# Windowed attention and pooling block with modulation, gates and layer norm

A Trainium2 kernel in Tile, and a series of changes to it. Each change is traced through the code, then its result is given.

`head` loads the first 1024 tokens, computes the adaptive shift and scale columns in `mod`, and splits the modulated blocks into high and low float32r parts held in the `sets` tiles. Projections run as quads, block products over sums and differences of 512-column blocks, and `ring` walks groups of quads tick by tick while `hooks` attach loads, splits and folds to chosen ticks. `attention` forms negated scores on the tensor engine, takes a row minimum that includes the negated sink in `nsink`, and gates its results; the later phases project, mix and normalise rows. Work issued back to back through `Ordered` keeps program order on its engine, and other ordering follows, among other things, from recorded tile accesses and from slots per tag. Each pool gives a tag a fixed number of slots, and a tile waits at its first write until one is free.

## The inputs

The reference program's inputs, by name, type and shape:

~~~text
x: float32 [1, 2048, 1024]
c: float32 [1, 1024]
rel_bias: float32 [32, 16]
w_ada: float32 [1, 1024, 3072]
b_ada: float32 [1, 3072]
w_in: float32 [1, 1024, 6400]
sinks: float32 [1, 16]
w_pool_mix: float32 [1, 4, 256, 256]
pool_scale: float32 [1, 1024]
w_attn_proj: float32 [1, 1024, 1024]
w_pool_proj: float32 [1, 1024, 1024]
w_out: float32 [1, 1024, 1024]
ln_gain: float32 [1, 1024]
ln_bias: float32 [1, 1024]
~~~

## The kernel

This version passes the check below. Parts that the changes do not touch are left out, as marked.

~~~python
import math
from contextlib import ExitStack
import numpy as np
import concourse.bass as bass
import concourse.tile as tile
from concourse import mybir
from concourse.masks import make_identity
from concourse._compat import with_exitstack
F32 = mybir.dt.float32
F32R = mybir.dt.float32r
AF = mybir.ActivationFunctionType
ALU = mybir.AluOpType
PSUM = bass.MemoryType.PSUM
DRAM = bass.MemoryType.DRAM
P = 128
D = 1024
S = 2048
KT = D // P
CH = 512
NCH = S // CH
NB = CH // P
HEADS = 16
HD = 64
WIN = 128
BUCKETS = 32
MAX_DIST = 128
BIG = 1.0e30
ALPHA = 2.0 ** 0.25
EPS = 1e-5
POOL_W = (2, 4, 8, 16)
ET = 384
TQ, TK, TV, TAG, TPG, TMA, TMP = 0, 8, 9, 10, 18, 26, 34
def buckets():
    dist = np.arange(WIN)
    exact = BUCKETS // 2
    d = np.maximum(dist, 1).astype(np.float32)
    large = exact + (
        np.log(d / np.float32(exact)) / np.float32(math.log(MAX_DIST / exact)) * np.float32(BUCKETS - exact)
    ).astype(np.int32)
    return np.where(dist < exact, dist, np.minimum(large, BUCKETS - 1))
class Ordered:
    def __init__(self, tc, engine):
        self.tc, self.engine = tc, engine
    def __getattr__(self, name):
        op = getattr(self.engine, name)
        return lambda *args, **kw: self.tc.keep_in_program_order(op(*args, **kw))
# ... lines 47 to 69 left out
):
    nc = tc.nc
    pe, act, dve, pool, sp = (Ordered(tc, e) for e in (nc.tensor, nc.scalar, nc.vector, nc.gpsimd, nc.sync))
    dp = ctx.enter_context(tc.tile_pool(name="dp", bufs=1, space=DRAM))
    cp = ctx.enter_context(tc.tile_pool(name="cp", bufs=1))
    ps = ctx.enter_context(tc.tile_pool(name="ps", bufs=1, space=PSUM))
    wp = ctx.enter_context(tc.tile_pool(name="wp", bufs=1))
    def set_tile(pl, n):
        return pl.tile([P, 4, 2, CH], F32R, tag=f"set_{n}", name=f"set_{n}")
    sets = {n: set_tile(cp, n) for n in ("B11", "T1", "T2", "B21")}
    ident = cp.tile([P, P], F32, name="ident")
    mod = cp.tile([P, 24], F32, name="mod")
    nsink = cp.tile([P, HEADS], F32, name="nsink")
    psc = cp.tile([P, KT], F32, name="psc")
    carry = cp.tile([P, KT, 16], F32, name="carry")
    fix = cp.tile([P, 4, 16], F32, name="fix")
    mhalf = cp.tile([P, 1], F32, name="mhalf")
    warm = cp.tile([P, 1], F32, name="warm")
    wmix_d = dp.tile([KT, P, 2, KT, P], F32, name="wmix_d")
    e_d = dp.tile([HEADS, ET], F32, name="e_d")
    e_rep = dp.tile([P, HEADS, ET], F32, name="e_rep")
    gate_d = dp.tile([KT, P], F32, name="gate_d")
    set_names = ("B11", "T1", "T2", "B21", "T3", "B22", "T4", "B12")
    def set_store(name):
        return {n: dp.tile([2, P, 2, CH], F32, name=f"{name}_{n}") for n in set_names}
    def split_store(name):
        return {n: dp.tile([4, P, 2, CH], F32, name=f"{name}_{n}_split") for n in set_names}
    b12_d = dp.tile([2, P, 2, CH], F32, name="b12_d")
# ... lines 98 to 102 left out
    gates_d = {n: dp.tile([2, KT, 2, P, CH], F32, name=f"{n}_d") for n in ("ag", "pg", "ma", "mp")}
    y_d = dp.tile([S // P, P, KT, P], F32, name="y_d")
    def as32(ap):
        return ap.bitcast(F32)
    def low(engine, dst, src, hi):
        engine.tensor_tensor(dst, src, as32(hi), ALU.subtract)
    def mm(*args, **kw):
        pe.matmul(*args, **kw)
    def mm3(acc, whi, wlo, uhi, ulo, start, stop, **kw):
        mm(acc, whi, uhi, start=start, stop=False, **kw)
        mm(acc, whi, ulo, start=False, stop=False, **kw)
        mm(acc, wlo, uhi, start=False, stop=stop, **kw)
    def bank(tag="mm"):
        return ps.tile([P, CH], F32, tag=tag, bufs={"mm": 4, "lg": 2, "pt": 1, "pv": 1}[tag], name=tag)
    class Pools:
        def __init__(self, name, **bufs):
            self.name, self.bufs = name, bufs
        def __enter__(self):
            self.stack = ExitStack()
            self.t = self.stack.enter_context(tc.tile_pool(name=self.name, bufs=1, reuse_waits="tile"))
            return self
        def __exit__(self, *e):
            self.stack.close()
        def weights(self):
            return wp.tile([P, 3, CH], F32, tag="W", bufs=2, name="W")
        def last(self, own):
            return (self.t if own else wp).tile([P, CH], F32, tag="A22", bufs=2, name="A22")
        def split(self):
            return wp.tile([P, D], F32R, tag="wset", bufs=4, name="w_set")
        def spare(self, dt=F32):
            return self.t.tile([P, D], dt, tag="spare", bufs=self.bufs["spare"], name="spare")
        def c(self, name="c", dt=F32, tag="c"):
            return self.t.tile([P, CH], dt, tag=tag, bufs=self.bufs[tag], name=name)
        def p(self, name):
            return self.c(name, tag="p")
    def split_set(name, i, src, n=1, eng=None):
        a, d = eng or (nc.scalar, nc.vector)
        t = sets[name]
        dst = t[:, i : i + n]
        hi, lo = dst[:, :, 0, :], dst[:, :, 1, :]
        if n == 1:
            hi, lo = t[:, i, 0, :], t[:, i, 1, :]
        a.copy(hi, src)
        low(d, lo, src, hi)
    def build(ph, name, half, src):
        r = ph.spare()
        nc.sync.dma_start(r, src[half].rearrange("p a b -> p (a b)"))
        split_set(name, 2 * half, r.rearrange("p (a b) -> p a b", a=2), 2)
    def fill_set(name, half, src, eng=None):
        dst = as32(sets[name][:, 2 * half : 2 * half + 2])
        (eng or nc.sync).dma_start(dst, src[2 * half : 2 * half + 2].rearrange("i p h c -> p i h c"))
    def put(store, name, i, src):
        sp.dma_start(store[name][i // 2, :, i % 2, :], src)
    def kept_parts(ph, dst, src):
        t = []
        def split():
            t.extend(ph.c(n, F32R) for n in ("k_hi", "k_lo"))
            act.copy(t[0], src())
            low(dve, t[1], src(), t[0])
        def keep():
            for h in range(2):
                sp.dma_start(dst[:, h, :], as32(t[h]))
# ... lines 165 to 167 left out
        def x(r, c):
            return b[r][:, c * CH : (c + 1) * CH]
        def fetch():
            b.extend((ph.spare(), ph.spare()))
            for r in range(2):
                load(b[r], r)
        def sub(out, a, c):
            return lambda: pool.tensor_tensor(x(*out), x(*a), x(*c), ALU.subtract)
# ... lines 176 to 192 left out
        def fetch():
            r.append(ph.spare())
            sp.dma_start(r[0], ain_d[0][name][half].rearrange("p a b -> p (a b)"))
# ... lines 196 to 201 left out
        def __init__(self, srcs, consume):
            self.srcs, self.consume = srcs, consume
        def load(self, ph, own, q=nc.sync, e=nc.gpsimd):
            self.w, self.a22 = ph.weights(), ph.last(own)
            x = self.w
            q.dma_start(x[:, 2, :], self.srcs[1][:, 0:CH])
            q.dma_start(self.a22, self.srcs[1][:, CH:])
            q.dma_start(x[:, 0, :], self.srcs[0][:, 0:CH])
            if e is not None:
                self.sum1(e)
        def sum1(self, e):
            e.tensor_tensor(self.w[:, 1, :], self.w[:, 2, :], self.a22, ALU.add)
        def mid(self, q=nc.gpsimd, e=nc.gpsimd):
            x = self.w
            e.tensor_tensor(x[:, 1, :], x[:, 1, :], x[:, 0, :], ALU.subtract)
            e.tensor_tensor(x[:, 2, :], x[:, 0, :], x[:, 2, :], ALU.subtract)
            q.dma_start(x[:, 0, :], self.srcs[0][:, CH:])
        def late(self, e=nc.gpsimd):
            x = self.w
            e.tensor_tensor(x[:, 0, :], x[:, 0, :], x[:, 1, :], ALU.subtract)
        def first(self):
            return self.w[:, 0:2]
        def second(self):
            return self.w[:, 0:2]
        def third(self):
            return self.w[:, 0:3:2]
    def halves(hi, lo):
        return [(hi[:, x * CH : (x + 1) * CH], lo[:, x * CH : (x + 1) * CH]) for x in range(2)]
    def by_two(t):
        return t.rearrange("p (a c) -> p a c", a=2)
    def pair_split(ph, raw, a=nc.scalar, d=nc.vector):
        hi, lo = ph.split(), ph.split()
        a.copy(by_two(hi), raw)
        low(d, by_two(lo), raw, by_two(hi))
        return halves(hi, lo)
    def half_split(ph, raw):
        s = ph.split()
        hi, lo = s[:, 0:CH], s[:, CH:]
        nc.scalar.copy(hi, raw)
        low(nc.vector, lo, raw, hi)
        return hi, lo
# ... lines 243 to 307 left out
    def defer(ticks, f):
        due.append((now[0] + ticks, len(due), f))
    def run_due(every=False):
        while due and (every or any(d[0] <= now[0] for d in due)):
            d = min(due, key=lambda d: d[:2])
            due.remove(d)
            d[2]()
    def ring(ph, groups, opened, hooks, nxt, after):
        pos = [0, 0]
        def tick():
            for f in hooks.get((pos[0], pos[1]), ()):
                f()
            for f in hooks.get((pos[0] - len(groups), pos[1]), ()):
                f()
            pos[1] += 1
            now[0] += 1
            run_due()
# ... lines 325 to 333 left out
        return result
    def steps(hooks, groups, start, todo):
        sizes = [5 * len(g) + 2 * len(n) for g, n in zip(groups, groups[1:] + [[]])]
        for offset, f in todo:
            gi, at = 0, int(start + offset)
            while at >= sizes[gi]:
                at -= sizes[gi]
                gi += 1
            hooks.setdefault((gi, at), []).append(f)
    PLAN = (
# ... lines 344 to 346 left out
    def set_half(ph, name, half, store):
        if store[name].shape[0] == 4:
            fill_set(name, half, store[name])
        else:
            build(ph, name, half, store[name])
    def planned(hooks, ph, store, last):
        for p, name, half in PLAN:
            if (p < 14) != last:
                continue
            key = (-1, p) if last else (0, p - 14)
            hooks.setdefault(key, []).append(lambda name=name, half=half: set_half(ph, name, half, store))
        return hooks
    def kv_quad(s):
        vts = []
        def consume(ph, mi, t, src):
            if mi == 0:
                take_k(s, t, src)
            else:
                vt = ph.c("vt")
                nc.scalar.copy(vt, src)
                vts.append((t, vt))
        def turn(i):
            if s > 0 and i == 0:
                nc.vector.tensor_copy(vv[:, 0], vv[:, 2 * NB])
            turn_v(*vts[i])
# ... lines 372 to 382 left out
    def wide(ph, i):
        return ph.t.tile([P, D], F32, tag=f"wide{i}", bufs=1, name=f"wide{i}")
    def attn_quad(s, m):
        def consume(ph, mi, t, src):
            k = m + mi
            g = ph.c("ga")
            nc.sync.dma_start(g, gates_d["ma"][s, k, t])
            if k not in ta:
                ta[k] = wide(ph, k)
            nc.vector.tensor_tensor(ta[k][:, t * CH : (t + 1) * CH], src, g, ALU.mult)
# ... lines 393 to 406 left out
    def load_z(ph, row):
        if row < S // P:
            zs[row] = [wide(ph, 2 + row % 6), 0]
            sp.dma_start(zs[row][0], xr[row * P : (row + 1) * P, :])
    def norm_row(ph, row, z):
        def small(name):
            return ph.t.tile([P, 1], F32, tag=name, bufs=2, name=name)
        total, mean, down, rs = (small(x) for x in ("total", "mean", "down", "rs"))
        def sums():
            act.activation(z, z, AF.Copy, accum_out=total)
        def squares():
            dve.tensor_scalar(mean, total, 1.0 / D, None, ALU.mult)
            dve.tensor_scalar(down, total, -1.0 / D, None, ALU.mult)
            act.activation(ph.spare(), z, AF.Square, bias=down, accum_out=rs)
        def power():
            dve.tensor_scalar(rs, rs, 1.0 / D, EPS, ALU.mult, ALU.add)
            pool.tensor_tensor(rs, rs, mhalf, ALU.pow)
            dve.scalar_tensor_tensor(z, z, mean, vec["gain"], ALU.subtract, ALU.mult)
        def scale():
            dve.scalar_tensor_tensor(z, z, rs, vec["lnb"], ALU.mult, ALU.add)
        def store():
            sp.dma_start(out[row * P : (row + 1) * P, :], z)
            defer(3, lambda: load_z(ph, row + 6))
# ... lines 430 to 432 left out
        def consume(ph, mi, n, src):
            z, n_done = zs[k + mi]
            zs[k + mi][1] += 1
            zn = z[:, n * CH : (n + 1) * CH]
            nc.vector.scalar_tensor_tensor(zn, zn, ALPHA, src, ALU.mult, ALU.add)
            if n_done:
                norm_row(ph, k + mi, z)
        return Quad(tuple(y_d[k + i].rearrange("p k q -> p (k q)") for i in range(2)), consume)
    def turn_v(t, vt):
        vtp = bank(("pt", "pv")[t]).rearrange("p (b a d) -> p b a d", b=NB, a=2)
        for b in range(NB):
            pe.transpose(vtp[:, b].rearrange("p a d -> p (a d)"), vt[:, b * P : (b + 1) * P], ident)
        dst = vv[:, 1 + NB * t : 1 + NB * (t + 1)]
        nc.scalar.copy(dst[:, :, :, 0:HD], vtp)
        for kv in range(2):
            low(nc.vector, dst[:, :, kv, HD:], vtp[:, :, kv, :], dst[:, :, kv, 0:HD])
# ... lines 449 to 458 left out
    def bias_rows(ph):
        rel = ph.t.tile([HEADS, BUCKETS], F32, tag="c", bufs=ph.bufs["c"], name="rel")
        nc.sync.dma_start(rel, relT)
        et = ph.t.tile([HEADS, ET], F32, tag="c", bufs=ph.bufs["c"], name="et")
# ... lines 463 to 475 left out
    def spread_bias(j):
        act.dma_start(e_rep[:, 2 * j : 2 * j + 2, :], e_d[2 * j : 2 * j + 2, :].partition_broadcast(P))
    def projection(us):
        acc = bank()
        def part(w, k0, k1):
            hi, lo = w
            for k in range(k0, k1):
                u = us[k // 4][:, k % 4]
                cols = slice(k * P, (k + 1) * P)
                mm3(acc, hi[:, cols], lo[:, cols], u[:, 0, :], u[:, 1, :], k == 0, k == KT - 1)
        return acc, part
    def moving_u():
        return (sets["B11"], sets["B21"]), (sets["T2"], sets["B22"])
# ... lines 489 to 499 left out
    def attention(ph, s, q0, nxt):
# ... lines 501 to 503 left out
        def ld(name, src):
            x = tp.tile([P, CH], F32, tag="ld", bufs=3, name=name)
            nc.sync.dma_start(x, src)
            return x
# ... lines 508 to 517 left out
        def take_q(acc):
            qs = tp.tile([P, 2, CH], F32R, tag="qs", bufs=3, name="qs")
# ... lines 520 to 522 left out
            for h in range(2):
                a, b = h * HD, (1 - h) * HD
                dve.scalar_tensor_tensor(
                    qs[b : b + HD, h, :], acc[a : a + HD, :], -0.125, as32(qs[a : a + HD, h, :]), ALU.mult, ALU.subtract
                )
            return qs
        def bias_tile(j):
            bt = tp.tile([P, 2, 2 * P], F32, tag="bt", bufs=2, name="bt")
            e_src = e_rep[:, 2 * j : 2 * j + 2, :]
            sp.dma_start(bt, bass.AP(e_src.tensor, e_src.offset + P - 1, [[HEADS * ET - 1, P], [ET, 2], [1, 2 * P]]))
            return bt
        def pool_sums(m, t, acc):
            g = m // 2
            w = POOL_W[g]
            vb = tp.tile([P, 16 + CH], F32, tag="vb", bufs=1, name="vb")
# ... lines 538 to 541 left out
            while k < w:
                nx = tp.tile([P, 16 + CH], F32, tag="nxt", bufs=3, name="nxt")
                lo_t = 16 - (w - 2 * k)
                pool.tensor_tensor(nx[:, lo_t:], cur[:, lo_t:], cur[:, lo_t - k : 16 + CH - k], ALU.add)
                cur, k = nx, 2 * k
            if s == 0 and t == 0:
                pool.tensor_tensor(cur[:, 16:32], cur[:, 16:32], fix[:, g, :], ALU.mult)
            return cur
        def pool_diff(m, cur, acc):
            pl = cur[:, 16:]
            dve.scalar_tensor_tensor(pl, pl, 1.0 / POOL_W[m // 2], acc, ALU.mult, ALU.subtract)
            return pl
        puts = []
        def later(*what):
            puts.append(what)
        kept = {}
        def finish(kind, store, m, t, src, gate):
            i, half = m // 2, m % 2
            x = kept[kind, half, t] = fresh.pop((kind, half, t), None) or stage(kind, half, t)
            pool.tensor_tensor(x, src, gate, ALU.mult)
            if (half, t) == (0, 0):
                later(store, "B11", i, x)
# ... lines 564 to 568 left out
            if (half, t) == (1, 0):
                later(store, "B21", i, x)
                return
            later(store, "B22", i, x)
            b11, t1, b21 = kept[kind, 0, 0], kept[kind, 0, 1], kept[kind, 1, 0]
            pool.tensor_tensor(t1, x, t1, ALU.subtract)
            later(store, "T2", i, t1)
            pool.tensor_tensor(b21, b21, t1, ALU.subtract)
            later(store, "T4", i, b21)
            pool.tensor_tensor(b11, t1, b11, ALU.subtract)
            later(store, "T3", i, b11)
        def score_mms(j, b, q, qs):
            k0 = P if s == 0 and b == 0 else 0
            lg = bank("lg").rearrange("p (h k) -> p h k", h=2)
            for h in range(2):
                for hl in range(2):
                    mm(
                        lg[:, h, k0:],
                        qs[:, h, q * P : (q + 1) * P],
# ... lines 588 to 592 left out
        def turn_mms(L, k0):
            pt = ps.tile([P, 2, 2, P], F32, tag="pt", bufs=1, name="pt")
            for hf in range(k0 // P, 2):
                for h in range(2):
                    pe.transpose(pt[:, hf, h, :], L[:, h, hf * P : (hf + 1) * P], ident)
            return pt
        def value_mms(j, b, k0, pth, ptl):
            pv = bank("pv")[:, 0 : 2 * P].rearrange("p (h q) -> p h q", h=2)
            todo = [(hf, x) for hf in range(k0 // P, 2) for x in (pth, ptl)]
            for n, (hf, x) in enumerate(todo):
                mm(pv, vv[:, b + hf, j // 4, :], x[:, hf], start=n == 0, stop=n == len(todo) - 1)
            return pv
        slots = []
# ... lines 606 to 609 left out
        N = KT * 2 * NB
        U = 2 * NB
        def stage(kind, half, t):
            return tp.tile([P, CH], F32, tag=f"{kind}{half}{t}", bufs=1, name=f"{kind}{half}{t}")
# ... lines 614 to 616 left out
        tiles = {0: fetch(*slots[0][:2])}
        parts, accs, sums = {}, {}, {}
        lgs, exps, Ls, pvs, outs, ags, pgs = {}, {}, {}, {}, {}, {}, {}
        opened = []
# ... lines 621 to 623 left out
        def early_hi(x, which):
            hi, lo = ph.split(), ph.split()
            pre[x, which] = hi, lo
            act.copy(by_two(hi), nxt_group[x].first())
        def early_lo(x, which):
            hi, lo = pre[x, which]
            low(dve, by_two(lo), nxt_group[x].first(), by_two(hi))
            if which:
                nxt_group[x].late()
        def pair(x, which):
            return halves(*pre[x, which])
        def fill_one(n):
            x = (n - 60) // 2 if n < 64 else (n - 64) // 2
            if n < 64:
                if n % 2 == 0:
                    opened.append([bank(), bank(), None, None])
                k = (n - 60) % 3 == 0
                product(opened[x][k], pair(x, 0)[k], "T1" if k else "B11", True)
            elif n % 2 == 0 and x < 2:
                opened[x][2:] = [bank("lg"), pair(x, 1)]
                product(opened[x][2], pair(x, 1)[1], "T2", True)
        for n in range(N + 5):
            j, t, b = n // U, n // NB % 2, n % NB
            if n < N:
                lgs[n] = score_mms(j, n % U, b, qs[j, t])
            pt = None
            if n - 2 in Ls:
                L, k0 = Ls.pop(n - 2)
# ... lines 652 to 655 left out
            if n - 3 in pvs:
                pv = pvs.pop(n - 3)
                jj, tt, bb = (n - 3) // U, (n - 3) // NB % 2, (n - 3) % NB
                if bb == 0:
                    outs[jj, tt] = tp.tile([P, CH], F32, tag="o", bufs=2, name="o")
                if bb == 1:
                    ags[jj, tt] = ld("ag", gates_d["ag"][s, jj, tt])
                o2 = tp.tile([HD, 2, P], F32, tag="o2", bufs=2, name="o2")
                act.copy(o2, pv[HD:])
                for h in range(2):
                    dve.tensor_tensor(
                        outs[jj, tt][h * HD : (h + 1) * HD, bb * P : (bb + 1) * P], pv[0:HD, h, :], o2[:, h, :], ALU.add
                    )
            if n - 1 in exps:
                E, e0, sm = exps[n - 1]
                act.activation(E[:, 0, e0:256], E[:, 0, e0:256], AF.Copy, scale=sm[:, 0:1])
            if pt is not None:
                h0 = k0 // P
                pth = tp.tile([P, 2, 2, P], F32R, tag="pth", bufs=2, name="pth")
                ptl = tp.tile([P, 2, 2, P], F32R, tag="ptl", bufs=2, name="ptl")
                act.copy(pth[:, h0:], pt[:, h0:])
            if n < N:
                lg, c0 = lgs.pop(n)
                L = tp.tile([P, 2, 260], F32, tag="L", bufs=3, name="L")
                nm = tp.tile([P, 2], F32, tag="nm", bufs=4, name="nm")
                sm = tp.tile([P, 2], F32, tag="sm", bufs=4, name="sm")
                act.copy(L[:, :, 256], nsink[:, 2 * j : 2 * j + 2])
                for h in range(2):
                    dve.tensor_tensor_reduce(
# ... lines 685 to 687 left out
                        1.0,
                        nsink[:, 2 * j + h : 2 * j + h + 1],
                        ALU.add,
                        ALU.min,
                        nm[:, h : h + 1],
# ... lines 693 to 701 left out
                exps[n] = (L, c0, sm)
            if pt is not None:
                low(dve, ptl[:, h0:], pt[:, h0:], pth[:, h0:])
            if n - 1 in exps:
                E, e0, sm = exps.pop(n - 1)
                dve.tensor_scalar(E[:, 1, e0:256], E[:, 1, e0:256], sm[:, 1:2], None, ALU.mult)
                Ls[n - 1] = (E, e0)
            i = n // 2
            if i < len(slots):
                kind, m, st = slots[i]
                if n % 2 == 0:
                    accs[kind, m, st], parts[i] = projection(us[st])
                parts[i](tiles[i // 2][1:], 4 * (n % 2), 4 * (n % 2) + 4)
            elif n >= 60:
                fill_one(n)
            if pt is not None:
                pvs[n - 2] = value_mms((n - 2) // U, (n - 2) % U, k0, pth, ptl)
            w = n // 4 + 1
            if n % 4 == 0 and 2 * w < len(slots):
                tiles[w] = fetch(*slots[2 * w][:2])
            if w in tiles and tiles[w][0] is not None:
                raw, hi, lo = tiles[w]
                if n % 4 == 1:
# ... lines 725 to 729 left out
            for st in range(2):
                if n % U == 6 + 2 * st - (U if st else 0) and (m := j + 1 - st) < KT and ("q", m, st) in accs:
                    qs[m, st] = take_q(accs.pop(("q", m, st)))
            for what in puts:
# ... lines 734 to 742 left out
            for st in range(2):
                if n % U == 3 + 2 * st and (j, st) in sums:
                    pgs[j, st] = ld("pg", gates_d["pg"][s, j, st])
                if n % U == ((4, 6 + (j + 1 < KT))[st]) and (j, st) in sums:
                    pl = pool_diff(j, sums.pop((j, st)), accs.pop(("mix", j, st)))
                    finish("p", pin_d[s], j, st, pl, pgs.pop((j, st)))
            for st in range(2):
                if n % U == 2 + 2 * st and ("mix", j, st) in accs:
                    sums[j, st] = pool_sums(j, st, accs["mix", j, st])
            for x in [x for x in outs if n == x[0] * U + x[1] * NB + NB + 2]:
                finish("a", ain_d[s], *x, outs.pop(x), ags.pop(x))
            if n in (26, 42):
                fill_set("T1", n // 42, nxt_store["T1"], sp)
            for start, name in ((57, "B11"), (58, "B21"), (59, "T2"), (61, "B22")):
                if n == start:
                    for half in range(2):
                        fill_set(name, half, nxt_store[name], sp)
            if n == 51:
                for q in nxt_group:
# ... lines 762 to 766 left out
    nc.vector.memset(mhalf, -0.5)
    nc.vector.memset(carry, 0.0)
    for g, w in enumerate(POOL_W):
        nc.vector.memset(fix[:, g, :], 1.0)
        for i in range(w - 1):
            nc.vector.memset(fix[:, g, i : i + 1], w / (i + 1.0))
    nc.scalar.activation(warm, mhalf, AF.Sigmoid)
    def fold_parts(ph, g):
        m, r, w = [], [], []
        def fetch(half):
            if half == 0:
                r.append(ph.c("mr"))
                sp.dma_start(r[0], mix[g])
            r.append(ph.spare())
            sp.dma_start(r[-1], wpt[g, half])
        def split(half):
            if half == 0:
                for n in ("mhi", "mlo"):
                    m.append(wp.tile([P, CH], F32R, tag="A22", bufs=2, name=n))
                act.copy(m[0], r[0])
                low(dve, m[1], r[0], m[0])
            w[:] = ph.split(), ph.split()
            act.copy(w[0], r[-1])
            low(dve, w[1], r[-1], w[0])
        def fold(half):
            mhi, mlo = m
            hi, lo = w
            for i in range(0, 4, 2):
                acc = bank("pt" if i else "pv").rearrange("p (e c) -> p e c", e=2)
                for e in range(2):
                    for ct in range(2):
                        a0 = ct * CH + (i + e) * P
                        cols = slice(ct * 256, (ct + 1) * 256)
                        mm3(acc[:, e], hi[:, a0 : a0 + P], lo[:, a0 : a0 + P], mhi[:, cols], mlo[:, cols], ct == 0, ct == 1)
                src = acc.rearrange("p e (m d) -> p e m d", m=2)
                st = [ph.c(n, F32R).rearrange("p (m e d) -> p m e d", m=2, e=2) for n in ("st_hi", "st_lo")]
                by = [x.rearrange("p m e d -> p e m d") for x in st]
                nc.scalar.copy(by[0], src)
                low(nc.vector, by[1], src, by[0])
                k = 4 * half + i
                for hl in range(2):
                    dst = wmix_d[2 * g : 2 * g + 2, :, hl, k : k + 2, :].rearrange("m p k d -> p m k d")
                    nc.gpsimd.dma_start(dst, as32(st[hl]))
        return (
            (0, lambda: fetch(0)),
            (1, lambda: split(0)),
            (2, lambda: (fold(0), fetch(1))),
            (3, lambda: split(1)),
            (4, lambda: fold(1)),
        )
    def modulate(u, k):
        dve.tensor_scalar(u, u, mod[:, 8 + k : 9 + k], mod[:, k : k + 1], ALU.mult, ALU.add)
    def gate_quads(s):
        kv, turn = kv_quad(s)
        quads = [kv]
        for name, base, kind in (("ag", TAG, "silu"), ("pg", TPG, "scaled"), ("ma", TMA, ""), ("mp", TMP, "")):
            for m in range(0, KT, 2):
                quads.append(gate_quad(s, name, base, m, kind))
        groups = [quads[i : i + 2] for i in range(0, 14, 2)] + [quads[14:15], quads[15:17]]
        return groups, turn
    def cols(t, n):
        return t[:, n * CH : (n + 1) * CH]
    def gate_modulation(ph, m, cb):
        wa = []
        def fetch():
            wa.append(ph.spare())
            sp.dma_start(wa[0], wada[m])
        def work():
            dve.tensor_tensor_reduce(
                wa[0], wa[0], cb, 1.0, mod[:, m : m + 1], ALU.mult, ALU.add, mod[:, m : m + 1]
            )
        return (0, fetch), (3, work)
    def head(ph):
        ct = ph.t.tile([P, KT], F32, tag="ct", bufs=1, name="ct")
        sg = ph.t.tile([P, KT], F32, tag="sg", bufs=1, name="sg")
        cb = ph.t.tile([P, D], F32, tag="cb", bufs=1, name="cb")
        big = kvp.tile([P, 4 * (P + 2 * CH)], F32, tag="kk", name="head_kk")
        small = kvp.tile([P, 2 * (2 * NB + 1) * P], F32, tag="vv", name="head_vv")
        early = [pl.tile([P, 4 * D], F32, tag=f"set_{n}", name=f"head_{n}") for n, pl in (("B22", cp), ("T3", ph.t), ("T4", ph.t))]
        places = [t[:, i * D : (i + 1) * D] for t in (*early, big) for i in range(4)]
        ws = [places[2 * k : 2 * k + 2] for k in range(KT)]
        late = [small[:, i * D : (i + 1) * D] for i in range(2)]
        sp.dma_start(ct, ccol)
        sp.dma_start(cb, c.partition_broadcast(P))
        act.dma_start(mod, bada)
        act.dma_start(psc, pscale)
        act.dma_start(nsink, sinks.partition_broadcast(P))
        act.activation(sg, ct, AF.Sigmoid)
        dve.tensor_tensor(ct, ct, sg, ALU.mult)
        act.activation(late[0], cb, AF.Sigmoid)
        dve.tensor_tensor(cb, cb, late[0], ALU.mult)
        dve.tensor_scalar(mod[:, KT:], mod[:, KT:], 1.0, None, ALU.add)
        xs, ts, sums, starts = {}, {}, {}, []
        def load(k):
            for w, m in zip(ws[k], (k, KT + k)):
                sp.dma_start(w, (wadat if m < KT else wada)[m])
            if k in (0, 1, 6, 7):
                t = ph.spare() if k < 2 else late[k - 6]
                xs[k] = cols(t, 0), cols(t, 1)
                sp.dma_start(t, xt[0, k])
                return
            if k < 4:
                xs[k] = [ph.c("x") for h in range(2)]
            else:
                xs[k] = [big[:, 4 * D :] if k == 5 else ph.c("x"), ph.last(True)]
            for h, x in enumerate(xs[k]):
                sp.dma_start(x, cols(xt[0, k], h))
        def pe_modulation(k):
            sums[k] = bank(("pv", "pt", "lg", "lg")[k % 4])
            for i in range(KT):
                mm(sums[k][:, 0:1], ws[k][0][:, i * P : (i + 1) * P], ct[:, i : i + 1], start=i == 0, stop=i == KT - 1)
        def modulation(k):
            m = KT + k
            w = ws[k][1]
            dve.tensor_tensor_reduce(w, w, cb, 1.0, mod[:, m : m + 1], ALU.mult, ALU.add, mod[:, m : m + 1])
            dve.tensor_tensor(mod[:, k : k + 1], mod[:, k : k + 1], sums[k][:, 0:1], ALU.add)
            for x in xs[k]:
                act.activation(x, x, AF.Identity, bias=mod[:, k : k + 1], scale=mod[:, m : m + 1])
        def minus(dst, a, b):
            dve.tensor_tensor(dst, a, b, ALU.subtract)
        def parts(name, i, src):
            split_set(name, i, src, eng=(act, dve))
        def upper(i):
            pe_modulation(i)
            modulation(i)
            b11, b12 = xs[i]
            t = ts[i] = ph.p("t")
            parts("B11", i, b11)
            minus(t, b12, b11)
            pool.dma_start(b12_d[i // 2, :, i % 2, :], b12)
            parts("T1", i, t)
        def lower(i):
            pe_modulation(4 + i)
            modulation(4 + i)
            b21, b22 = xs[4 + i]
            parts("B21", i, b21)
            minus(ts[i], b22, ts[i])
            parts("T2", i, ts[i])
        def rest_sums(i):
            minus(xs[i][0], ts[i], xs[i][0])
            minus(xs[4 + i][0], xs[4 + i][0], ts[i])
        groups, turn = gate_quads(0)
        grp = groups[0]
        opened = [[bank(), bank(), None, None] for q in grp]
        def products(i):
            for w, (a, b, _, _) in zip(starts, opened):
                product(a, w[0], "B11", True, i, i + 1)
                product(b, w[1], "T1", True, i, i + 1)
        for k in range(KT):
            load(k)
            if k < 2:
                grp[k].load(ph, False, sp, None)
        upper(0)
        upper(1)
        for q in grp:
            q.sum1(dve)
            starts.append(pair_split(ph, q.first(), act, dve))
        upper(2)
        products(0)
        for q in grp:
            q.mid(pool, pool)
        upper(3)
        products(1)
        lower(0)
        products(2)
        lower(1)
        products(3)
        rest_sums(0)
        lower(2)
        rest_sums(1)
        for x, q in enumerate(grp):
            if x:
                lower(3)
            opened[x][3] = pair_split(ph, q.second(), act, dve)
            q.late(pool)
        rest_sums(3)
        rest_sums(2)
        dve.tensor_scalar(nsink, nsink, -1.0, None, ALU.mult)
        late_sets(cp, "B22")
        late_sets(ph.t, "T3", "T4")
        parts("T4", 1, xs[5][0])
        rest = [
            lambda name=name, src=src, ks=ks: [parts(name, i, src(i)) for i in ks]
            for name, src, ks in (
                ("T3", lambda i: xs[i][0], range(4)),
                ("B22", lambda i: xs[4 + i][1], range(4)),
                ("T4", lambda i: xs[4 + i][0], (0, 2, 3)),
            )
        ]
        return groups, turn, opened, cb, rest
    def first_phase(ph, groups, turn, opened, cb, rest):
        hooks = {}
        def at(group, pos, f):
            hooks.setdefault((group, pos), []).append(f)
        for g in range(4):
            steps(hooks, groups, (14, 42, 70, 94)[g], fold_parts(ph, g))
        for i in range(2):
            at(1, 1 + 2 * i, lambda i=i: turn(i))
        for j in range(KT):
            at(3 + j // 2, 3 + 5 * (j % 2), lambda j=j: spread_bias(j))
        for i in range(4):
            ks = (i, 4 + i)
            todo = sums_to(
                ph,
                u1_d,
                i,
                lambda x, r, ks=ks: sp.dma_start(x, xt[1, ks[r]]),
                lambda x, r, ks=ks: modulate(x, ks[r]),
                True,
            )
            steps(hooks, groups, (1, 29, 57, 80)[i], todo)
        for i in range(8):
            steps(hooks, groups, 28 * (i // 2) + 20 + i % 2, gate_modulation(ph, 2 * KT + i, cb))
        for n, f in zip((1, 2, 4), rest):
            at(0, n, f)
        at(0, 3, lambda: bias_rows(ph))
        for half in range(2):
            at(-1, 3 + half, lambda half=half: build(ph, "T2", half, b12_d))
        return ring(ph, groups, opened, hooks, [], lambda tick: first_q(ph, tick))
    def second_phase(ph, opened, groups, turn):
        hooks = {(1, 1 + 2 * i): [lambda i=i: turn(i)] for i in range(2)}
        for p, name, half in ((0, "T3", 0), (1, "T3", 1), (3, "T4", 0), (5, "T4", 1)):
            hooks.setdefault((0, p), []).append(lambda name=name, half=half: fill_set(name, half, u1_d[name]))
        cb = ph.t.tile([P, D], F32, tag="cb", bufs=1, name="cb")
        def gate_rows():
            nc.scalar.dma_start(gate_d.rearrange("k p -> p k"), mod[:, 16:24], allow_slow_non_contiguous=True)
            nc.scalar.dma_start(cb, gate_d.rearrange("k p -> (k p)").partition_broadcast(P))
        hooks[(0, 2)] = [gate_rows]
        def load_wo(x, k):
            for n in range(2):
                sp.dma_start(cols(x, n), wout[k, n])
        halves_of = [(name, half) for name in set_names[:-1] for half in range(2)]
        for i in range(4):
            ks = (i, 4 + i)
            todo = sums_to(
                ph,
                wo_d,
                i,
                lambda x, r, ks=ks: load_wo(x, ks[r]),
                lambda x, r: dve.tensor_tensor(x, x, cb, ALU.mult),
                False,
            )
            steps(hooks, groups, 5 + 26.5 * i, todo)
            for n in range(4):
                if halves_of:
                    steps(hooks, groups, 19 + 26.5 * i + 2.6 * n, resplit(ph, *halves_of.pop(0)))
        for half in range(2):
            hooks.setdefault((-1, 3 + half), []).append(lambda half=half: fill_set("T2", half, u1_d["B12"]))
        return ring(ph, groups, opened, hooks, [], lambda tick: first_q(ph, tick))
    def pairs(make):
        return [[make(m), make(m + 2)] for m in (0, 4)]
    kv_stack = ExitStack()
    kvp = kv_stack.enter_context(tc.tile_pool(name="kvp", bufs=1))
    def late_sets(pl, *names):
        for n in names:
            sets[n] = set_tile(pl, n)
    with Pools("g0", spare=2, p=4, c=5) as ph:
        started = head(ph)
        kk = kvp.tile([P, 2, 2, P + 2 * CH], F32R, tag="kk", name="kk")
        vv = kvp.tile([P, 2 * NB + 1, 2, P], F32R, tag="vv", name="vv")
# ... lines 1027 to 1030 left out
    with Pools("g1", spare=2, p=4, c=5) as ph:
        late_sets(ph.t, "T4", "T3")
        q0 = second_phase(ph, opened, *gates1)
    with Pools("a1") as ph:
# ... lines 1035 to 1038 left out
    with Pools("mix", spare=2, p=4, c=5) as ph:
        late_sets(ph.t, "T3", "T4")
        for k in range(4, KT):
            ta[k] = wide(ph, k)
        phases = []
        for s in range(2):
            phases.append((pairs(lambda m, s=s: attn_quad(s, m)) if s else attn0, ain_d[s]))
            phases.append((pairs(lambda m, s=s: pool_quad(s, m)), pin_d[s]))
        outs = [out_quad(k) for k in range(0, S // P, 2)]
        phases.append(([outs[i : i + 2] for i in range(0, 8, 2)], wo_d))
        for i, (groups, store) in enumerate(phases):
            hooks = {}
            if i == 0:
                for p, name, half in ((0, "T3", 0), (1, "T3", 1), (3, "T4", 0), (5, "T4", 1)):
                    hooks.setdefault((0, p), []).append(lambda name=name, half=half: fill_set(name, half, ain0_d[name]))
            else:
                planned(hooks, ph, store, False)
            after, nxt = None, []
            if i + 1 < len(phases):
                planned(hooks, ph, phases[i + 1][1], True)
                nxt = phases[i + 1][0][0]
                after = lambda tick, nxt=nxt: [front(ph, q, tick) for q in nxt]
            else:
                for name, src in (("gain", gain), ("lnb", lnb)):
                    vec[name] = wide(ph, len(vec))
# ... lines 1064 to 1066 left out
            if i in (2, 4):
                ta.clear()
            opened = ring(ph, groups, opened, hooks, nxt, after)
_INS = ['xt', 'xr', 'c', 'ccol', 'relT', 'wadat', 'wada', 'bada', 'win', 'wpt', 'sinks', 'mix', 'pscale', 'wap', 'wpp', 'wout', 'gain', 'lnb']
_OUT = (S, D)
def kernel(**inputs):
    import concourse.bacc as _bacc
    import concourse.tile as _tile
    from concourse.bass_utils import run_bass_kernel_spmd as _run
    a = {k: np.asarray(v) for k, v in inputs.items()}
    x = a["x"][0]
    wi = a["w_in"][0]
    def m_tiles(w, order=range(KT)):
        return w.reshape(KT, P, -1, P)[list(order)].transpose(2, 1, 0, 3).reshape(-1, P, D)
    by_halves = (0, 2, 4, 6, 1, 3, 5, 7)
    pin = 2 * D + 2 * P
    laid = {
        "xt": x.reshape(2, 2, CH, KT, P).transpose(0, 3, 4, 1, 2).reshape(2, KT, P, 2 * CH),
        "xr": x,
        "c": a["c"][0],
        "ccol": a["c"][0].reshape(KT, P).T,
        "relT": a["rel_bias"].T,
        "wadat": m_tiles(a["w_ada"][0][:, : 8 * P]),
        "wada": a["w_ada"][0].T.reshape(24, P, D),
        "bada": a["b_ada"][0].reshape(24, P).T,
        "win": np.concatenate([m_tiles(wi[:, :pin]), m_tiles(wi[:, pin + D :])]),
        "wpt": wi[:, pin : pin + D].T.reshape(4, 2, P, 2, CH).transpose(0, 3, 2, 1, 4).reshape(4, 2, P, D),
        "sinks": a["sinks"][0],
        "mix": a["w_pool_mix"][0].reshape(4, 2, P, 256).transpose(0, 2, 1, 3).reshape(4, P, 512),
        "pscale": a["pool_scale"][0].reshape(KT, P).T,
        "wap": m_tiles(a["w_attn_proj"][0], by_halves),
        "wpp": m_tiles(a["w_pool_proj"][0], by_halves),
        "wout": a["w_out"][0].reshape(KT, P, 2, CH).transpose(0, 2, 1, 3),
        "gain": a["ln_gain"][0],
        "lnb": a["ln_bias"][0],
    }
    nc = _bacc.Bacc("TRN2", target_bir_lowering=False, num_devices=1)
    arrays, args = {}, []
    for name in _INS:
        v = np.ascontiguousarray(laid[name])
        arrays[f"in_{name}_dram"] = v
        args.append(nc.dram_tensor(f"in_{name}_dram", v.shape, mybir.dt.from_np(v.dtype), kind="ExternalInput").ap())
    args.append(nc.dram_tensor("out_0_dram", _OUT, F32, kind="ExternalOutput").ap())
# ... lines 1110 to 1114 left out
~~~

## The check

Each version is built for the chip and then run in the instruction-level simulator with its race detector on. The run must end, and the outputs must be finite and agree with the reference within bounds. A version can fail by a data race (a PSUM bank conflict among them), a semaphore race, a deadlock, NaN or inf, wrong values, a read of memory that it has not written, or a refusal by the build. The simulator fills memory that was never written with NaN and refuses most reads of bytes that still belong to an earlier tile. Tile gives a tile its slot at its first write; tiles of one tag take their slots in the order in which the code first writes them, while other ready work may be reordered; a deadlock over slots is found when the kernel is built.

## Change 1, to the kernel above

~~~diff
--- before.py
+++ after.py
@@ -782,7 +782,7 @@
         def split(half):
             if half == 0:
                 for n in ("mhi", "mlo"):
-                    m.append(wp.tile([P, CH], F32R, tag="A22", bufs=2, name=n))
+                    m.append(ph.t.tile([P, CH], F32R, tag="A22", bufs=2, name=n))
                 act.copy(m[0], r[0])
                 low(dve, m[1], r[0], m[0])
             w[:] = ph.split(), ph.split()
@@ -865,10 +865,7 @@
                 xs[k] = cols(t, 0), cols(t, 1)
                 sp.dma_start(t, xt[0, k])
                 return
-            if k < 4:
-                xs[k] = [ph.c("x") for h in range(2)]
-            else:
-                xs[k] = [big[:, 4 * D :] if k == 5 else ph.c("x"), ph.last(True)]
+            xs[k] = [ph.c("x") if k < 4 else ph.p("x") for h in range(2)]
             for h, x in enumerate(xs[k]):
                 sp.dma_start(x, cols(xt[0, k], h))
         def pe_modulation(k):
@@ -890,11 +887,12 @@
             pe_modulation(i)
             modulation(i)
             b11, b12 = xs[i]
-            t = ts[i] = ph.p("t")
+            t = ts[i] = stages[i]()
             parts("B11", i, b11)
             minus(t, b12, b11)
             pool.dma_start(b12_d[i // 2, :, i % 2, :], b12)
             parts("T1", i, t)
+        stages = (lambda: ph.last(True), lambda: ph.last(True), lambda: ph.c("t"), lambda: big[:, 4 * D :])
         def lower(i):
             pe_modulation(4 + i)
             modulation(4 + i)
@@ -941,17 +939,11 @@
             q.late(pool)
         rest_sums(3)
         rest_sums(2)
-        dve.tensor_scalar(nsink, nsink, -1.0, None, ALU.mult)
         late_sets(cp, "B22")
         late_sets(ph.t, "T3", "T4")
-        parts("T4", 1, xs[5][0])
         rest = [
-            lambda name=name, src=src, ks=ks: [parts(name, i, src(i)) for i in ks]
-            for name, src, ks in (
-                ("T3", lambda i: xs[i][0], range(4)),
-                ("B22", lambda i: xs[4 + i][1], range(4)),
-                ("T4", lambda i: xs[4 + i][0], (0, 2, 3)),
-            )
+            lambda name=name, src=src: [parts(name, i, src(i)) for i in range(4)]
+            for name, src in (("T3", lambda i: xs[i][0]), ("B22", lambda i: xs[4 + i][1]), ("T4", lambda i: xs[4 + i][0]))
         ]
         return groups, turn, opened, cb, rest
     def first_phase(ph, groups, turn, opened, cb, rest):
@@ -959,7 +951,7 @@
         def at(group, pos, f):
             hooks.setdefault((group, pos), []).append(f)
         for g in range(4):
-            steps(hooks, groups, (14, 42, 70, 94)[g], fold_parts(ph, g))
+            steps(hooks, groups, 28 * g, fold_parts(ph, g))
         for i in range(2):
             at(1, 1 + 2 * i, lambda i=i: turn(i))
         for j in range(KT):
~~~

The change redistributes `head`'s `xs` and `ts` tiles over tags, takes `mhi` and `mlo` from `ph.t`, starts the folds at `28 * g`, splits all of `T4` in `rest`, and drops a `nsink` line. Two things are to be checked: whether `ts[0]` and `ts[1]` release their `A22` slots before `mhi` and `mlo` need them, and whether `nsink` holds the negated sinks when `attention` reads it.

`stages` gives `ts[0]` and `ts[1]` the two `A22` slots of `ph.t`. Their last readers are the `minus` lines of `rest_sums(0)` and `rest_sums(1)`, issued in `head` before any fold, so both slots come free. `nsink` loses its only printed negation and would reach `attention` as plain sinks, a second fault; slot deadlocks are met first, while the kernel is built.

With `28 * g`, fold 0 runs `fetch(0)` at tick 0 and `split(0)` at tick 1. `fetch(0)` takes a `spare`, whose 2 slots are held by `xs[0]` and `xs[1]`. Their last readers are the `T3` parts in `rest`, also at tick 1 but hooked after the fold, so `act.copy(w[0], r[-1])` precedes them on the ordered `act`.

The circle closes: `sp.dma_start(r[-1], wpt[g, half])` finds 0 slots free, the slots wait for the `T3` copies, these wait for `act.copy(w[0], r[-1])`, and that waits for the load. The 4 `p` slots, held by `xs[4]` and `xs[5]` until later `rest` copies, stick behind the same `act` order.

Verdict: it deadlocks.

Result: the version deadlocked.

~~~text
DeadlockException: Deadlock detected!
Tile u2_495 (needed by I-497, InstTensorCopy from kernel.py::271) is waiting for a slot of tag 'p' of pool 'g0' (bufs=4); all of that tag's slots are held by x_241, x_242, x_247, x_248.
Tile spare_514 (needed by I-515, InstDMACopy from kernel.py::46) is waiting for a slot of tag 'spare' (without tag= or offset=, a tile's tag is its name) of pool 'g0' (bufs=2); all of that tag's slots are held by spare_211, spare_220.
Tile W_685 (needed by I-687, InstDMACopy from kernel.py::207) is waiting for a slot of tag 'W' (without tag= or offset=, a tile's tag is its name) of pool 'wp' (bufs=2); all of that tag's slots are held by W_213, W_222.
[cut]
~~~

## Change 2, to the kernel above

~~~diff
--- before.py
+++ after.py
@@ -846,6 +846,7 @@
         places = [t[:, i * D : (i + 1) * D] for t in (*early, big) for i in range(4)]
         ws = [places[2 * k : 2 * k + 2] for k in range(KT)]
         late = [small[:, i * D : (i + 1) * D] for i in range(2)]
+        by_pe = KT + 6
         sp.dma_start(ct, ccol)
         sp.dma_start(cb, c.partition_broadcast(P))
         act.dma_start(mod, bada)
@@ -853,13 +854,14 @@
         act.dma_start(nsink, sinks.partition_broadcast(P))
         act.activation(sg, ct, AF.Sigmoid)
         dve.tensor_tensor(ct, ct, sg, ALU.mult)
+        dve.tensor_scalar(mod[:, KT:], mod[:, KT:], 1.0, None, ALU.add)
+        dve.tensor_scalar(nsink, nsink, -1.0, None, ALU.mult)
         act.activation(late[0], cb, AF.Sigmoid)
         dve.tensor_tensor(cb, cb, late[0], ALU.mult)
-        dve.tensor_scalar(mod[:, KT:], mod[:, KT:], 1.0, None, ALU.add)
         xs, ts, sums, starts = {}, {}, {}, []
         def load(k):
             for w, m in zip(ws[k], (k, KT + k)):
-                sp.dma_start(w, (wadat if m < KT else wada)[m])
+                sp.dma_start(w, (wadat if m < by_pe else wada)[m])
             if k in (0, 1, 6, 7):
                 t = ph.spare() if k < 2 else late[k - 6]
                 xs[k] = cols(t, 0), cols(t, 1)
@@ -873,13 +875,25 @@
                 sp.dma_start(x, cols(xt[0, k], h))
         def pe_modulation(k):
             sums[k] = bank(("pv", "pt", "lg", "lg")[k % 4])
-            for i in range(KT):
-                mm(sums[k][:, 0:1], ws[k][0][:, i * P : (i + 1) * P], ct[:, i : i + 1], start=i == 0, stop=i == KT - 1)
+            for n, m in enumerate((k, KT + k)):
+                if m < by_pe:
+                    for i in range(KT):
+                        mm(
+                            sums[k][:, n : n + 1],
+                            ws[k][n][:, i * P : (i + 1) * P],
+                            ct[:, i : i + 1],
+                            start=i == 0,
+                            stop=i == KT - 1,
+                        )
         def modulation(k):
             m = KT + k
-            w = ws[k][1]
-            dve.tensor_tensor_reduce(w, w, cb, 1.0, mod[:, m : m + 1], ALU.mult, ALU.add, mod[:, m : m + 1])
-            dve.tensor_tensor(mod[:, k : k + 1], mod[:, k : k + 1], sums[k][:, 0:1], ALU.add)
+            if m < by_pe:
+                both = mod.rearrange("p (a k) -> p a k", a=3)[:, 0:2, k]
+                dve.tensor_tensor(both, both, sums[k][:, 0:2], ALU.add)
+            else:
+                w = ws[k][1]
+                dve.tensor_tensor_reduce(w, w, cb, 1.0, mod[:, m : m + 1], ALU.mult, ALU.add, mod[:, m : m + 1])
+                dve.tensor_tensor(mod[:, k : k + 1], mod[:, k : k + 1], sums[k][:, 0:1], ALU.add)
             for x in xs[k]:
                 act.activation(x, x, AF.Identity, bias=mod[:, k : k + 1], scale=mod[:, m : m + 1])
         def minus(dst, a, b):
@@ -941,7 +955,6 @@
             q.late(pool)
         rest_sums(3)
         rest_sums(2)
-        dve.tensor_scalar(nsink, nsink, -1.0, None, ALU.mult)
         late_sets(cp, "B22")
         late_sets(ph.t, "T3", "T4")
         parts("T4", 1, xs[5][0])
@@ -1086,7 +1099,7 @@
         "c": a["c"][0],
         "ccol": a["c"][0].reshape(KT, P).T,
         "relT": a["rel_bias"].T,
-        "wadat": m_tiles(a["w_ada"][0][:, : 8 * P]),
+        "wadat": m_tiles(a["w_ada"][0][:, : 14 * P]),
         "wada": a["w_ada"][0].T.reshape(24, P, D),
         "bada": a["b_ada"][0].reshape(24, P).T,
         "win": np.concatenate([m_tiles(wi[:, :pin]), m_tiles(wi[:, pin + D :])]),
~~~

The change computes modulation rows 8 to 13 on the tensor engine from a longer `wadat`, and moves the plus-one on `mod` and the negation of `nsink` earlier. Two things are to be checked: whether the second accumulation into `sums[k]` leaves the finished first column intact, and whether `both` pairs columns `k` and `KT + k` of `mod` with the two sums in that order.

For `k` from 0 to 5, eight matmuls accumulate into column 0 of `sums[k]`, then eight into column 1, each group opening with `start=i == 0`. Both columns share one 2 KiB bank. The Trainium skill's page on PSUM states that an opening matmul clears the written bits of the bank, not its data. Column 0 gets no further matmul, so its finished sum stays; the other seven matmuls of the second group add to column 1.

`mod` has 24 columns, and the view with `a=3` maps `(a, k)` to column `8 * a + k`. `[:, 0:2, k]` is therefore `k` and `KT + k`, and `enumerate((k, KT + k))` puts their sums in columns 0 and 1. The order agrees.

The longer `wadat` holds tiles 0 to 13, and `load` takes it exactly for `m < by_pe`, with `by_pe` 14. Tiles 14 and 15 stay with `wada` and the reduction. The one is added to `mod[:, KT:]` once, and `nsink` is negated once, because its later line is removed.

Verdict: it passes the check.

Result: the version passed the check.

## Change 3, on top of change 2

~~~diff
--- before.py
+++ after.py
@@ -861,7 +861,7 @@
         xs, ts, sums, starts = {}, {}, {}, []
         def load(k):
             for w, m in zip(ws[k], (k, KT + k)):
-                sp.dma_start(w, (wadat if m < by_pe else wada)[m])
+                sp.dma_start(w, (wadat if m < KT else wada)[m])
             if k in (0, 1, 6, 7):
                 t = ph.spare() if k < 2 else late[k - 6]
                 xs[k] = cols(t, 0), cols(t, 1)
~~~

The change makes `load` choose between `wadat` and `wada` by comparing `m` with `KT` in place of `by_pe`. Two things are to be checked: whether each `ws[k][n]` that `pe_modulation` multiplies has the contracted dimension on its partitions, and whether each `ws[k][1]` that `modulation` reduces against `cb` has the output dimension there.

`pe_modulation` multiplies `ws[k][n]` for every `m < by_pe`, with `by_pe` 14: `ws[k][0]` for all eight `k`, and `ws[k][1]` for `k` from 0 to 5. The tiles with `m` from 0 to 7 still come from `wadat`, where `m_tiles` puts the contracted index on partitions. Tiles 8 to 13 now come from `wada`, which is `a["w_ada"][0].T.reshape(24, P, D)`: partition p is output `m * 128 + p`, and the free index is the input.

A matmul contracts over partitions, so column 1 at partition q becomes the sum over i and p of w_ada[i * 128 + q, m * 128 + p] times `ct[p, i]`. The needed element is w_ada[i * 128 + p, m * 128 + q]. Both tiles have shape 128 by 1024, so the build accepts it.

`modulation` reduces `ws[k][1]` against `cb` only for `m` of 14 and 15. These are `wada` tiles with outputs on partitions, so that place holds. The wrong sums enter `mod` columns 8 to 13, which scale `xs[0]` to `xs[5]`, so the modulated inputs are wrong.

Verdict: it gives wrong values.

Result: the version gave wrong values.

~~~text
output 0 (1, 2048, 1024): relative error 1.154e+00 (under 2e-2 is asked for); farthest at (0, 1300, 543): -18.20808982849121 for 20.120952606201172
~~~
